# A change to a kernel

A Trainium2 kernel in raw Bass. Each change is traced through the code before it is run; then its result is given, and at the end why.

## The inputs

From the reference program:

~~~python
D_MODEL = 1024
BATCH = 1
SEQ = 1024
DEPTH = 1
HEAD_DIM = 64
BLOCK_Q = 128
NORM_EPS = 1e-6
NEG_INF = -1e30
ATTN_SCALE = HEAD_DIM ** -0.5
SWA_HEADS = 4
SWA_KV_HEADS = 2
SWA_GROUP = SWA_HEADS // SWA_KV_HEADS
SWA_WINDOW = 128
FOX_HEADS = 4
SB_HEADS = 4
DSA_HEADS = 4
IDX_HEADS = 4
IDX_DIM = 64
IDX_SCALE = IDX_DIM ** -0.5
DSA_TOPK_MAX = 256
T5_BUCKETS = 32
T5_MAX_DISTANCE = 128
T5_HEADS = SWA_HEADS + DSA_HEADS
N_BRANCHES = 4
BRANCH_WIDTH = 4 * HEAD_DIM
N_GROUPS = 4
EXPERTS_PER_GROUP = 8
N_EXPERTS = N_GROUPS * EXPERTS_PER_GROUP
EXPERT_FF = 512
TOP_K_IN_GROUP = 2
MOE_BLOCK = 128
IN_COLS = sum(IN_SPLITS)
kernel_name = 'hybrid_gated_swa_fox_stickbreak_dsa_hmoe'
_drawn_inputs = setup_inputs
def setup_inputs(seed: int = 0) -> dict:
    key = jax.random.key(seed)
    ks = jax.random.split(key, 17)
    f32 = jnp.float32
    nrm = lambda k, shp: jax.random.normal(k, shp, f32)
    return {
        'x': nrm(ks[0], (BATCH, SEQ, D_MODEL)),
        'norm_mix_g': 1.0 + 0.02 * nrm(ks[1], (DEPTH, D_MODEL)),
        'w_in': nrm(ks[2], (DEPTH, D_MODEL, IN_COLS)) * D_MODEL ** -0.5,
        'forget_bias': jax.random.uniform(ks[3], (DEPTH, FOX_HEADS), f32, 1.0, 5.0),
        'attn_sinks': 0.5 * nrm(ks[4], (DEPTH, SWA_HEADS)),
        'qk_gain': 1.0 + 0.02 * nrm(ks[5], (DEPTH, 3, 2, HEAD_DIM)),
        'w_branch': nrm(ks[6], (DEPTH, N_BRANCHES, BRANCH_WIDTH, D_MODEL)) * BRANCH_WIDTH ** -0.5,
        'w_out': nrm(ks[7], (DEPTH, D_MODEL, D_MODEL)) * D_MODEL ** -0.5,
        't5_table': 0.5 * nrm(ks[8], (T5_BUCKETS, T5_HEADS)),
        'norm_ffn_g': 1.0 + 0.02 * nrm(ks[9], (DEPTH, D_MODEL)),
        'w_router_group': nrm(ks[10], (DEPTH, D_MODEL, N_GROUPS)) * D_MODEL ** -0.5,
        'b_router_group': 0.01 * nrm(ks[11], (DEPTH, N_GROUPS)),
        'w_router_expert': nrm(ks[12], (DEPTH, D_MODEL, N_EXPERTS)) * D_MODEL ** -0.5,
        'b_router_expert': 0.01 * nrm(ks[13], (DEPTH, N_EXPERTS)),
        'w_expert_up': nrm(ks[14], (DEPTH, N_EXPERTS, D_MODEL, 2 * EXPERT_FF)) * D_MODEL ** -0.5,
        'w_expert_down': nrm(ks[15], (DEPTH, N_EXPERTS, EXPERT_FF, D_MODEL)) * EXPERT_FF ** -0.5,
    }
def setup_inputs(seed=0):
    import zlib
    import numpy as np
    out = dict(_drawn_inputs(seed))
    spreads = {}
    factors = {'attn_sinks': 200.0, 'qk_gain': 4.021, 'b_router_group': 10.437, 'b_router_expert': 3.004}
    for name, (base, spread) in spreads.items():
        noise = np.random.default_rng([zlib.crc32(name.encode()), seed]).standard_normal(out[name].shape)
        drawn = base * np.exp(spread * noise) if base else spread * noise
        out[name] = jnp.asarray(drawn.astype(out[name].dtype))
    for name, factor in factors.items():
        out[name] = (out[name] * factor).astype(out[name].dtype)
    return out
~~~

## The kernel

This version passes the check below. Parts that the changes do not touch are left out, as marked.

~~~python
from contextlib import ExitStack, contextmanager
import numpy as np
import concourse.bass as bass
from concourse import mybir
ALU = mybir.AluOpType
ACT = mybir.ActivationFunctionType
AX = mybir.AxisListType.X
F32 = mybir.dt.float32
FR = mybir.dt.float32r
BF16 = mybir.dt.bfloat16
I32 = mybir.dt.int32
U32 = mybir.dt.uint32
# ... lines 13 to 15 left out
KC = D // P
NT = T // P
# ... lines 18 to 54 left out
def multiply(pe, out, lhs, rhs, after_first=None):
    for k, ((a_hi, a_lo), (b_hi, b_lo)) in enumerate(zip(lhs, rhs)):
# ... lines 57 to 99 left out
class GateStream:
    def __init__(self, nc, c, sem):
        sb = lambda n, s, d=F32: c.enter_context(nc.sbuf_tensor(n, s, d))
        self.raw = [sb(f"gs_raw{s}", [P, KC * P]) for s in range(3)]
# ... lines 104 to 116 left out
def project(nc, a, ident, hT, stream, selm, sel_at, qkh, qkl, vtok):
# ... lines 118 to 121 left out
    with ExitStack() as c:
        sb = lambda n, s, d=F32: c.enter_context(nc.sbuf_tensor(n, s, d))
        sem = c.enter_context(semaphores(nc))
        raw, wh, wl = stream.raw, stream.wh, stream.wl
# ... lines 126 to 187 left out
        def parts_of(p):
            if p >= V_PIECES:
                c = p - V_PIECES
                return flat(wh[c % 2][:, :, :]), flat(wl[c % 2][:, :, :]), raw[p % 3][:, :]
            if p < 4:
                return flat(vh[:, 2 * p:2 * p + 2, :]), flat(vl[:, 2 * p:2 * p + 2, :]), raw[p % 3][:, :]
            j = (p - 4) * 4
            return flat(vh1[:, j:j + 4, :]), flat(vl1[:, j:j + 4, :]), raw[p % 3][:, 0:4 * V1]
        @block.sync
        def _(sp):
# ... lines 198 to 201 left out
            def load(p):
# ... lines 203 to 212 left out
                sp.dma_start(raw[p % 3][:, 0:n], src).then_inc(w_loaded[p % 3], 16)
# ... lines 214 to 244 left out
            for k in range(QK_CHUNKS):
# ... lines 246 to 248 left out
                if k == IDX_Q + 1:
                    sp.wait_ge(stored, 32 * (IDX_Q + 2))
                    sp.wait_ge(v_multiplied, 2 * NT)
                    for part, qk in enumerate((qkh, qkl)):
# ... lines 253 to 261 left out
        def _(pool):
# ... lines 263 to 276 left out
            def low(p):
                pool.wait_ge(w_high, p + 1)
                hi, lo, src = parts_of(p)
                pool.tensor_tensor(lo, src, hi.bitcast(F32), ALU.subtract).then_inc(w_low, 1)
            for p in range(pieces):
                low(p)
        @block.scalar
        def _(act):
# ... lines 285 to 295 left out
            def high(p):
# ... lines 297 to 340 left out
            for t in range(NT - 2):
                if t < 4:
                    high(t)
# ... lines 344 to 348 left out
            for n in range(2 * NT):
                v_out(n)
                if n in after_v:
                    high(after_v[n])
            high(V_PIECES + 2)
            for ck in range(1, QK_CHUNKS + 1):
# ... lines 355 to 360 left out
                if ck >= 2:
                    high(V_PIECES + ck + 1)
# ... lines 363 to 373 left out
        def _(dve):
# ... lines 375 to 379 left out
            def h_lo(t):
                dve.wait_ge(h_high, t + 1)
                hi, lo = (n[:, :, t * P:(t + 1) * P] for n in hT)
                dve.tensor_tensor(lo, pt[t % 2][:, :, :], hi.bitcast(F32), ALU.subtract).then_inc(h_low, 1)
# ... lines 384 to 407 left out
            def out_low(k):
                dve.wait_ge(o_high, k + 1)
                dve.tensor_tensor(ol[:, :], ob[:, :], oh[:, :].bitcast(F32), ALU.subtract).then_inc(o_low, 1)
# ... lines 411 to 423 left out
            def pick_round():
# ... lines 425 to 431 left out
                for j, acc in enumerate(accs):
                    dve.wait_ge(picked, n - 1 + j)
                    dve.max(top8[j][:, :], acc).then_inc(picked, 1)
                for j, acc in enumerate(accs):
# ... lines 436 to 462 left out
        def _(pe):
# ... lines 464 to 541 left out
            for k in range(2, QK_CHUNKS):
                first = (k - FIRST_UNIT_CHUNK) * 4
                hooks = [{}, {}]
                for n, u in enumerate(range(first, first + 4)):
# ... lines 546 to 551 left out
def select_and_gate(nc, a, hT, stream, slots, selm, sel_at, qkh, qkl, gatesT, crow, t5line):
    with ExitStack() as c:
# ... lines 554 to 570 left out
        raw, wh, wl = stream.raw, stream.wh, stream.wl
# ... lines 572 to 600 left out
        def _(sp):
            def load(k):
                sp.wait_ge(w_low, GATE_PIECE + k - 2)
                sp.dma_start(raw[place(k)][:, :], a["w_gate"][k]).then_inc(w_loaded[place(k)], 16)
# ... lines 605 to 608 left out
            for part, qk in enumerate((qkh, qkl)):
# ... lines 610 to 631 left out
        def _(pool):
# ... lines 633 to 639 left out
            def low(k):
                pool.wait_ge(w_high, GATE_PIECE + k + 1)
                w2 = wh[side(k)][:, :, :].rearrange("p k n -> p (k n)")
                pool.tensor_tensor(wl[side(k)][:, :, :].rearrange("p k n -> p (k n)"), raw[place(k)][:, :],
                                   w2.bitcast(F32), ALU.subtract).then_inc(w_low, 1)
            low(2)
            low(3)
            pool.wait_ge(lines_out, 2)
            pool.dma_start(t5line.rearrange("v h n -> h v n"), lines[:, :, :]).then_inc(lines_stored, 16)
            low(4)
# ... lines 650 to 654 left out
            low(5)
            low(6)
# ... lines 657 to 663 left out
            low(7)
            low(8)
# ... lines 666 to 668 left out
            low(9)
            low(10)
# ... lines 671 to 673 left out
            low(11)
# ... lines 675 to 678 left out
            for k in range(12, NG):
                low(k)
            pool.wait_ge(c_stored, 112)
        @block.scalar
        def _(act):
# ... lines 684 to 689 left out
            def high(k):
                act.wait_ge(w_loaded[place(k)], raw_count(k))
                act.wait_ge(gated, k * 2 - 2)
                act.activation(wh[side(k)][:, :, :], raw[place(k)][:, :].rearrange("p (k n) -> p k n", k=KC),
# ... lines 694 to 702 left out
            for k in range(NG):
                if k + 2 < NG:
                    high(k + 2)
                sigmoid(k)
        @block.vector
        def _(dve):
# ... lines 709 to 720 left out
            dve.tensor_tensor(fb[:, :], fb[:, :], fa[:, :], ALU.subtract).then_inc(f_dve, 1)
# ... lines 722 to 726 left out
            dve.tensor_tensor(fhl[:, 1, :], fg[:, :], f32(fhl[:, 0, :]), ALU.subtract).then_inc(f_dve, 1)
# ... lines 728 to 732 left out
            for number, pair in enumerate(PICK_PAIRS):
                pick_rounds = TOPK // 8
                accs = [selm[:, sel_at[i]:sel_at[i] + i + 1, :].rearrange("p b k -> p (b k)") for i in pair]
                if number == 0:
                    pick_rounds -= EARLY_ROUNDS
                    dve.sem_inc(picked, 2)
                else:
                    for i in pair:
# ... lines 741 to 743 left out
                with dve.Fori(0, pick_rounds) as rnd:
                    for j, acc in enumerate(accs):
# ... lines 746 to 748 left out
                    for j, acc in enumerate(accs):
# ... lines 750 to 757 left out
                if number == 1:
# ... lines 759 to 764 left out
                    for h in range(NH):
                        half = slice(h % 2 * BAND, (h % 2 + 1) * BAND)
                        dve.tensor_scalar(slots.t5[:, NH + h, :], tp[2 + h // 2][:, half], slots.far[:, h:h + 1], None,
                                          ALU.subtract).then_inc(tiles_made, 1)
# ... lines 769 to 816 left out
class HeadSlots:
# ... lines 818 to 833 left out
    def add(self, nc, c, numbers):
# ... lines 835 to 837 left out
        for s in range(2):
            for n, made in enumerate(self.parts.values()):
# ... lines 840 to 865 left out
def mix(nc, a, ident, lg, slots, selm, sel_at, oh_at, oh, ol, qkh, qkl, vtok, crow, gatesT, out, h2d, landed):
# ... lines 867 to 869 left out
    groups, first_group, key_end, o_group = [], [], [], {}
    def add_o_group(u, w):
        H, i = ATT_UNITS[w]
        if H % 2 == 1 and i % 4 == 3:
            o_group[H // 2, i // 4] = len(groups)
# ... lines 875 to 890 left out
    with ExitStack() as c:
# ... lines 892 to 928 left out
        ROW = 4 * T
# ... lines 930 to 935 left out
        class Split:
            def __init__(self, name, high_at, low_at):
                self.raw = over(f"{name}_raw", [P, T], low_at)
                self.high = over(f"{name}_high", [P, T], high_at, FR)
                self.low = over(f"{name}_low", [P, T], low_at, FR)
        wb = [Split("mg_wb0", keep_at[0], keep_at[1]), Split("mg_wb1", slots.t5_at, slots.t5_at + ROW)]
        slot_2 = slots.shared_at[1]
        wo = [Split(f"or_wo{k}", at, at + ROW) for k, at in enumerate((t_at, slot_2, slot_2 + 2 * ROW, x_at, pT_at, v_at))]
        wo += wb
# ... lines 945 to 971 left out
        wb_high = sem("mg_wb_high")
        wb_low = sem("mg_wb_low")
# ... lines 974 to 977 left out
        wo_high = sem("or_wo_high")
        wo_low = sem("or_wo_low")
# ... lines 980 to 1018 left out
            return t[u % 2] if kind_of(u) == "swa" else x[u % 2]
        def o_parts(g):
            pair, half, _ = groups[g][2]
            H = 2 * pair
            chunk = 2 * branch[HEADS[H][0]] + HEADS[H][1] // 2
            return [part_[:, chunk, half * HALF:(half + 1) * HALF] for part_ in (oh, ol, o_raw)]
        last_of = lambda kind: (KINDS.index(kind) + 1) * PER_KIND - 1
        @block.sync
        def _(sp):
            def load_v(kind):
                first, last = v_head(kind, 0) * (HD + 1), (v_head(kind, NH - 1) + 1) * (HD + 1)
                place, h = v_place[kind]
                at = h * (HD + 1)
                sp.dma_start(place[:, :, at:at + last - first], vtok[:, first:last].rearrange("(b p) d -> p b d", p=P)).then_inc(v_loaded[kind], 16)
            def load_wb(k):
                sp.dma_start(wb[k % 2].raw[:, :], a["w_br"][k].rearrange("p k n -> p (k n)") if len(a["w_br"].shape) == 4
                             else a["w_br"][k]).then_inc(wb_loaded[k % 2], 16)
            def load_gate(n):
                k, j = divmod(n, NB)
                sp.dma_start(gt[n % 4], gatesT[k * 4 + ORDER[j]]).then_inc(g_loaded[n % 4], 16)
            def load_wo(k):
                sp.dma_start(wo[k].raw[:, :], a["w_out"][:, k, :]).then_inc(wo_loaded[k], 16)
            def load_x(tile):
                sp.dma_start(xt[tile % 2][:, :], x_in[tile]).then_inc(x_loaded[tile % 2], 16)
            load_v(KINDS[0])
            sp.wait_ge(slots.zeroed, 8)
            load_head(sp, slots, 2, qkh, qkl, crow)
            load_head(sp, slots, 3, qkh, qkl, crow)
            load_v(KINDS[1])
            for H in range(len(HEADS)):
                if H + 4 < len(HEADS):
                    after(sp, logits, (H + 1) * NT - 1)
                    load_head(sp, slots, H + 4, qkh, qkl, crow)
                if H == 2:
                    load_v(KINDS[2])
                if H == 5:
                    after(sp, shaped, last_of("sb"))
                    load_wb(0)
                    after(sp, summed, last_of("sb"))
                    load_v(KINDS[3])
                if H == 9:
                    after(sp, shaped, last_of("dsa"))
                    for n in range(4):
                        load_gate(n)
            after(sp, shaped, last_of("swa"))
            load_wb(1)
            after_keys(sp, turned, last_of("swa"))
            load_wo(0)
            after(sp, summed, N - 1)
            load_wo(1)
            for n in range(4, NP):
                k, j = divmod(n, NB)
                if j == 0 and k + 1 < KC:
                    sp.wait_ge(multiplied, n)
                    load_wb(k + 1)
                sp.wait_ge(gated, n - 3)
                load_gate(n)
                if j == 1 and k + 1 <= 5:
                    load_wo(k + 1)
            sp.wait_ge(multiplied, NP - NB)
            load_wo(6)
            sp.wait_ge(multiplied, NP)
            load_wo(7)
            sp.dma_start(gcol[:, :], a["ffn_gain_cols"]).then_inc(small_loaded, 16)
            sp.dma_start(br[:, :], a["b_router"].to_broadcast([P, 36])).then_inc(small_loaded, 16)
            load_x(0)
            load_x(1)
            sp.dma_start(wr[:, :, :], a["w_router"]).then_inc(small_loaded, 16)
            sp.dma_start(g[:, :], a["norm_ffn_g"].to_broadcast([P, D])).then_inc(small_loaded, 16)
            for tile in range(NT):
                s = tile % 2
                sp.wait_ge(x2_made, tile + 1 + (tile == LAST))
                if tile + 2 < NT:
                    load_x(tile + 2)
                sp.dma_start(tiles(out)[tile], x2[s][:, :]).then_inc(x2_stored[s], 16)
                sp.wait_ge(h2_made, tile + 1)
                sp.dma_start(tiles(h2d)[tile], h2[s][:, :]).then_inc(h2_stored[s], 16)
        @block.gpsimd
        def _(pool):
            slots.zero(pool, (2, 3))
# ... lines 1099 to 1108 stand in the diff
                W = len(keys(u)) * P
                after(act, logits, u)
                if u % PER_KIND >= 2:
                    act.wait_ge(scanned, u % PER_KIND - 1)
                act.activation(t[u % 2][:, 0:W], s_ps[u % 2][:, 0:W], ACT.Sigmoid, scale=-1.0).then_inc(soft, 1)
            def weigh(u):
                kind, W = kind_of(u), len(keys(u)) * P
                done = weighed[u // PER_KIND]
                nm = negmax[u % 4][:, 0:1]
                after(act, shaped, u)
                if kind == "dsa":
                    act.activation(x[u % 2][:, 0:W], x[u % 2][:, 0:W], ACT.Exp, bias=nm, scale=-1.0).then_inc(done, 1)
                    return
                after_keys(act, turned, u - 2)
                if kind == "fox":
                    act.activation(x[u % 2][:, 0:W], s_ps[u % 2][:, 0:W], ACT.Exp, bias=nm).then_inc(done, 1)
                else:
                    act.activation(t[u % 2][:, BAND - W:BAND + 1], x[u % 2][:, BAND - W:BAND + 1], ACT.Exp, bias=nm,
                                   scale=-1.0, accum_out=den[u % 4][:, :]).then_inc(done, 1)
            def copy_turned(g, u):
                _, b, n = groups[g]
                done = copied[groups[g][0] // PER_KIND]
                after_group(act, turned, g)
                if b is None:
                    hi, _, raw = o_parts(g)
                    act.activation(hi, flat(t_ps[g % 2]), ACT.Copy)
                    act.activation(raw, flat(t_ps[g % 2]), ACT.Copy).then_inc(done, 1)
                    return
                if b == 0:
                    after(act, summed, u - 2)
                act.activation(pT[u % 2][:, b:b + n, :], t_ps[g % 2][:, 0:n, :], ACT.Copy).then_inc(done, 1)
            def wb_hi(k):
                act.wait_ge(wb_loaded[k % 2], 16 * (k // 2 + 1))
                if k >= 2:
                    act.wait_ge(multiplied, NB * (k - 1))
                act.activation(wb[k % 2].high[:, :], wb[k % 2].raw[:, :], ACT.Copy).then_inc(wb_high, 1)
            def wo_hi(k):
                act.wait_ge(wo_loaded[k], 16)
                act.activation(wo[k].high[:, :], wo[k].raw[:, :], ACT.Copy).then_inc(wo_high, 1)
            table = lambda kind: "sigmoid_and_others" if kind == "sb" else "natural_log_exp_and_others"
            act.preload_act_table_set(table(KINDS[0]))
            for u in range(N + 2):
                if 1 <= u <= N and kind_of(u - 1) != "sb":
                    weigh(u - 1)
                if 0 < u < N and table(kind_of(u)) != table(kind_of(u - 1)):
                    act.preload_act_table_set(table(kind_of(u)))
                if u < N and kind_of(u) == "sb":
                    soften(u)
                if u >= 2:
                    for n in range(first_group[u - 2], first_group[u - 1]):
                        copy_turned(n, u - 2)
                if u == 12 * NT + 4:
                    wb_hi(0)
                if u == 13 * NT + 1:
                    wb_hi(1)
                if u == 14 * NT + 1:
                    wo_hi(0)
            copy_turned(len(groups) - 1, N)
            for k in range(KC):
                if 2 <= k + 1 < KC:
                    wb_hi(k + 1)
                if k == KC - 1:
                    wo_hi(6)
                if k + 1 <= 5:
                    wo_hi(k + 1)
            wo_hi(7)
            def square(tile, cols, total, made_):
                act.wait_ge(x2_made, made_)
                act.activation(junk[:, cols], x2[tile % 2][:, cols], ACT.Square, accum_out=total).then_inc(squared, 1)
            def invert(tile, total, scale, bias):
                act.activation(ls[:, tile:tile + 1], total, ACT.Ln, scale=scale, bias=bias).then_inc(rooted, 1)
                act.wait_ge(rooted, tile + 1)
                act.activation(rs[:, tile:tile + 1], ls[:, tile:tile + 1], ACT.Exp, scale=-0.5).then_inc(inverted, 1)
            def copy(tile, k0, k1, n):
                act.wait_ge(x2_turned, n)
                if tile >= 2:
                    act.wait_ge(routed, tile - 1)
                act.activation(hT[tile % 2][:, k0:k1, :], tp[:, k0 * P:k1 * P].rearrange("p (k n) -> p k n", n=P),
                               ACT.Copy).then_inc(hT_made, 1)
            for tile in range(LAST):
                square(tile, slice(0, D), ss[:, tile:tile + 1], tile + 1)
                act.wait_ge(squared, tile + 1)
                invert(tile, ss[:, tile:tile + 1], 1.0 / D, EPS)
                copy(tile, 0, KC, tile + 1)
            square(LAST, slice(0, HALF), ss[:, LAST:LAST + 1], NT)
            copy(LAST, 0, KC // 2, NT)
            square(LAST, slice(HALF, D), ss[:, NT:NT + 1], NT + 1)
            act.wait_ge(squared, NT + 1)
            act.wait_ge(half_mean, 1)
            invert(LAST, ss[:, NT:NT + 1], 1.0 / D, ss[:, LAST:LAST + 1])
            copy(LAST, KC // 2, KC, NT + 1)
        @block.vector
        def _(dve):
            chain = Chain(dve_chain)
            def bias_and_peak(out, scores, bias, start, peak):
                return dve.tensor_tensor_reduce(out, scores, bias, -1.0, start, ALU.add, ALU.min, peak)
            def shape(u):
                H, i = ATT_UNITS[u]
                kind, h = HEADS[H]
                W = len(keys(u)) * P
                S, X = s_ps[u % 2], x[u % 2]
                peak = negmax[u % 4][:, :]
                done = shaped[u // PER_KIND]
                if kind == "fox":
                    after(dve, logits, u)
                    dve.tensor_reduce(peak, S[:, 0:W], AX, ALU.max, negate=True).then_inc(done, 1)
                    return
                if kind == "sb":
                    if u % PER_KIND == 0:
                        dve.wait_ge(made, 2)
                    dve.wait_ge(soft, u % PER_KIND + 1)
                    if u % PER_KIND >= 2:
                        after(dve, shaped, u - 2)
                    from_newest = t[u % 2][:, 0:W][:, ::-1]
                    dve.tensor_tensor_scan(keep[u % 2][:, T - W:T][:, ::-1], from_newest, from_newest, 1.0,
                                           ALU.mult, ALU.min).then_inc(scanned, 1)
                    after_keys(dve, turned, u - 2)
                    dve.wait_ge(scanned, u % PER_KIND + 1)
                    dve.tensor_tensor(X[:, 0:W], keep[u % 2][:, T - W + 1:T + 1], keep[u % 2][:, T - W:T],
                                      ALU.subtract).then_inc(done, 1)
                    return
                after_keys(dve, turned, u - 2)
                if kind == "swa":
                    if i < 2:
                        chain.did(dve.tensor_copy(X[:, BAND:BAND + 1], slots.sink_neg[:, h:h + 1]))
                    after(dve, logits, u)
                    bias_and_peak(X[:, BAND - W:BAND], S[:, 0:W], slots.t5[:, h, BAND - W:], slots.sink_neg[:, h:h + 1],
                                  peak).then_inc(done, 1)
                    return
                T5 = slots.t5[:, NH + h, :]
                after(dve, logits, u)
                if i < 2:
                    bias_and_peak(X[:, 0:W], S[:, 0:W], T5[:, BAND - W:], -PICKED, peak).then_inc(done, 1)
                    return
                n0 = W - BAND
                sel = selm[:, sel_at[i]:sel_at[i] + i + 1, :].rearrange("p b k -> p (b k)")
                chain.did(dve.tensor_tensor(X[:, n0:W], S[:, n0:W], T5, ALU.add))
                chain.did(bias_and_peak(X[:, 0:n0], S[:, 0:n0], sel[:, 0:n0], -PICKED, part[u % 2][:, :]))
                chain.wait(dve)
                bias_and_peak(X[:, n0:W], X[:, n0:W], sel[:, n0:W], part[u % 2][:, 0:1], peak).then_inc(done, 1)
            def finish(u):
                H, i = ATT_UNITS[u]
                kind, h = HEADS[H]
                O = o_ps[u % 2]
                pair = H // 2
                place = o[:, i, H % 2 * HD:(H % 2 + 1) * HD]
                done = finished[u // PER_KIND]
                after(dve, summed, u)
                if i % 4 == 0 and H % 2 == 0 and pair:
                    after_group(dve, turned, o_group[pair - 1, i // 4])
                if kind == "sb":
                    dve.tensor_copy(place, O[:, 0:HD]).then_inc(done, 1)
                    return
                total = den[u % 4][:, :] if kind == "swa" else O[:, HD:HD + 1]
# ... lines 1263 to 1276 stand in the diff
                if tile >= 2:
                    dve.wait_ge(projected, tile - 1)
                dve.wait_ge(added, (NB - 1) * k1)
                here = merged[:, k0:k1, tile * P:(tile + 1) * P]
                dve.tensor_scalar(mh[s][:, k0:k1, :], here, 1.0, None, ALU.mult).then_inc(m_high, 1)
                part_count[0] += 1
                dve.wait_ge(m_high, part_count[0])
                dve.tensor_tensor(ml[s][:, k0:k1, :], here, mh[s][:, k0:k1, :].bitcast(F32), ALU.subtract).then_inc(m_low, 1)
            for u in range(N + 3):
                if u < N:
# ... lines 1287 to 1298 stand in the diff
                dve.wait_ge(g_loaded[n % 4], 16 * (n // 4 + 1))
                dve.wait_ge(multiplied, n + 1)
                if j == 0:
                    dve.tensor_tensor(total, s_ps[n % 2][:, :], gt[n % 4], ALU.mult).then_inc(gated, 1)
                    continue
                m = k * (NB - 1) + j - 1
                if m >= 2:
                    dve.wait_ge(added, m - 1)
                dve.tensor_tensor(tmp[m % 2], s_ps[n % 2][:, :], gt[n % 4], ALU.mult).then_inc(gated, 1)
                dve.wait_ge(gated, n + 1)
# ... lines 1309 to 1325 stand in the diff
            def add_x(tile, cols, n):
                s = tile % 2
                dve.wait_ge(projected, n)
                dve.wait_ge(x_loaded[s], 16 * (tile // 2 + 1))
                if tile >= 2:
                    dve.wait_ge(x2_stored[s], 16 * (tile // 2))
                    dve.wait_ge(squared, tile - 1)
                    dve.wait_ge(x2_turned, tile - 1)
                    dve.wait_ge(h2_made, tile - 1)
                dve.tensor_tensor(x2[s][:, cols], yp[s][:, cols], xt[s][:, cols], ALU.add).then_inc(x2_made, 1)
            def norm(tile):
                s = tile % 2
                dve.wait_ge(inverted, tile + 1)
                dve.wait_ge(x2_made, tile + 1 + (tile == LAST))
                if tile >= 2:
                    dve.wait_ge(h2_stored[s], 16 * (tile // 2))
                dve.scalar_tensor_tensor(h2[s][:, :], x2[s][:, :], rs[:, tile:tile + 1], g[:, :], ALU.mult, ALU.mult).then_inc(h2_made, 1)
            def log(tile):
                dve.wait_ge(routed, tile + 1)
                dve.scalar_tensor_tensor(lg[:, tile, :], lp[tile % 2][:, 0:36], rs[:, tile:tile + 1], br[:, :], ALU.mult,
                                         ALU.add).then_inc(logged, 1)
            for tile in range(LAST):
                if tile:
                    log(tile - 1)
                add_x(tile, slice(0, D), tile + 1)
                if tile + 2 < NT:
                    parts(tile + 2)
                norm(tile)
            log(LAST - 1)
            add_x(LAST, slice(0, HALF), NT)
            dve.wait_ge(squared, NT)
            dve.tensor_scalar(ss[:, LAST:LAST + 1], ss[:, LAST:LAST + 1], 1.0 / D, EPS, ALU.mult, ALU.add).then_inc(half_mean, 1)
            add_x(LAST, slice(HALF, D), NT + 1)
            norm(LAST)
            log(LAST)
        @block.tensor
        def _(pe):
            def score(u):
                H, i = ATT_UNITS[u]
                kind, h = HEADS[H]
                s = H % SLOTS_QK
                if i == 0:
                    pe.wait_ge(slots.loaded[s], loads_of(H))
                after_scores_read(pe, u - 2)
                k0 = keys(u)[0] * P
                W = len(keys(u)) * P
                second = slots.qc[s] if kind == "fox" else slots.q[s]
                for f in range(0, W, HALF):
                    n = min(HALF, W - f)
                    masked = kind in ("fox", "sb") and f + n == W
                    if masked:
                        mask = slots.causal if kind == "fox" else slots.strict
                        pe.matmul(s_ps[u % 2][:, W - P:W], slots.identb[:, :], mask[:, :],
                                  start=True, stop=False, skip_group_check=True)
                    for j, (q, k) in enumerate(((slots.q[s], slots.kh[s]), (second, slots.kl[s]))):
                        last = pe.matmul(s_ps[u % 2][:, f:f + n], q[:, i * P:(i + 1) * P], k[:, k0 + f:k0 + f + n],
                                         start=(j == 0 and not masked), stop=(j == 1), skip_group_check=masked)
                last.then_inc(logits[u // PER_KIND], 1)
            def turn(u):
                after(pe, shaped if kind_of(u) == "sb" else weighed, u)
                first = BAND - len(keys(u)) * P if kind_of(u) == "swa" else 0
                for g in range(first_group[u], key_end[u]):
                    _, b, n = groups[g]
                    after_group(pe, copied, g - 2)
                    for j in range(n):
                        at = first + (b + j) * P
                        last = pe.transpose(t_ps[g % 2][:, j, :], weights_of(u)[:, at:at + P], ident[:, :])
                    last.then_inc(turned[u // PER_KIND], 1)
                for g in range(key_end[u], first_group[u + 1]):
                    turn_o(g)
            def turn_o(g):
                u, _, (pair, half, w) = groups[g]
                after(pe, finished, w)
                after_group(pe, copied, g - 2)
                for j in range(4):
                    last = pe.transpose(t_ps[g % 2][:, j, :], o[:, half * 4 + j, :], ident[:, :])
                last.then_inc(turned[u // PER_KIND], 1)
            def apply(u):
                H, i = ATT_UNITS[u]
                kind, h = HEADS[H]
# ... lines 1406 to 1410 left out
                values, first = v_place[kind]
                f = (first + kv_head(kind, h)) * (HD + 1)
                width = HD + 1 if kind in ("fox", "dsa") else HD
                for j, kb in enumerate(ks):
                    last = pe.matmul(o_ps[u % 2][:, 0:width], pT[u % 2][:, j, :], values[:, kb, f:f + width],
# ... lines 1416 to 1426 left out
            def branch_product(n):
                k, j = divmod(n, NB)
                b = ORDER[j]
                if j == 0:
                    pe.wait_ge(wb_low, k + 1)
# ... lines 1432 to 1437 left out
                weights = [(wb[k % 2].high[:, at:at + P], wb[k % 2].low[:, at:at + P]) for at in (2 * b * P, (2 * b + 1) * P)]
# ... lines 1439 to 1448 left out
            def partial(tile, k, h, first, final):
# ... lines 1450 to 1452 left out
                pe.matmul(bank, mh[s][:, k, :], wo[k].high[:, cols], start=first, stop=False)
                pe.matmul(bank, mh[s][:, k, :], wo[k].low[:, cols], start=False, stop=False)
                return pe.matmul(bank, ml[s][:, k, :], wo[k].high[:, cols], start=False, stop=final)
# ... lines 1456 to 1472 left out
            for tile in range(LAST):
# ... lines 1474 to 1482 left out
                for k in range(KC):
                    if tile == 0:
                        pe.wait_ge(wo_low, k + 1)
# ... lines 1486 to 1511 left out
class WeightRing:
    def __init__(self, nc, c, sem):
        sb = lambda n, s, d=F32: c.enter_context(nc.sbuf_tensor(n, s, d))
        self.raw = [sb(f"ex_raw{g}", [P, PAIR, D]) for g in range(RAW)]
# ... lines 1516 to 1525 left out
def load_pair(sp, a, ring, slot, e, j):
# ... lines 1527 to 1529 left out
    sp.dma_start(ring.raw[slot][:, :, :], src[:, k:k + PAIR, :]).then_inc(ring.w_loaded[slot], 16)
def split_high(act, ring, slot, r):
    act.activation(ring.wh[r][:, :, :], ring.raw[slot][:, :, :], ACT.Copy).then_inc(ring.w_high, 1)
def split_low(dve, ring, slot, r):
    dve.tensor_tensor(ring.wl[r][:, :, :], ring.raw[slot][:, :, :], ring.wh[r][:, :, :].bitcast(F32),
                      ALU.subtract).then_inc(ring.w_low, 1)
def route_and_experts(nc, a, ident, lg, eblk, pairs, slots, h2d, out, ring, landed):
    with ExitStack() as c:
# ... lines 1538 to 1559 left out
        before = sb("rt_before", [P, P], BF16)
# ... lines 1561 to 1571 left out
        number = sb("rt_number", [P, NT, 2], BF16)
# ... lines 1573 to 1672 left out
        def _(dve):
# ... lines 1674 to 1697 left out
            step(dve.tensor_tensor(gs[:, :, :], g, bc(m0[:, :, :], G4), ALU.subtract))
# ... lines 1699 to 1710 left out
            step(dve.tensor_tensor(ratio[:, :, :], m2[:, :, :], m1[:, :, :], ALU.subtract))
# ... lines 1712 to 1720 left out
            step(dve.tensor_tensor(base[:, :], bend[:, :], nblk[:, :], ALU.subtract))
# ... lines 1722 to 1764 left out
            def low(b, s, j, skipped=0):
                dve.wait_ge(w_high, position(b, j) + 1 - skipped)
                split_low(dve, ring, place(s, j), place(s, j) % RING)
            def x_lo(b, s):
                dve.wait_ge(x_high, b + 1)
                dve.tensor_tensor(xl[s][:, :, :], xp[:, :, :], xh[s][:, :, :].bitcast(F32), ALU.subtract).then_inc(x_low, 1)
# ... lines 1771 to 1774 left out
            def a_lo(b):
                dve.wait_ge(a_high, b + 1)
                dve.tensor_tensor(al[:, :, :], ap_[:, :, :], ah[:, :, :].bitcast(F32), ALU.subtract).then_inc(a_low, 1)
# ... lines 1778 to 1787 left out
            low(0, 0, 0)
            gate_up(0, position(0, 0))
            low(0, 0, 1)
            low(0, 0, 2)
            dve.wait_ge(planned, 1)
            n = trips(dve)
            with dve.Fori(0, n) as it:
                for s in range(2):
                    b = it * 2 + s
                    low(b, s, 3)
                    a_lo(b)
                    low(b, s, 4)
                    low(b, s, 5)
                    x_lo(b + 2, s)
                    low(b + 1, 1 - s, 0)
                    gate_up(b + 1, position(b, UP_PAIRS))
                    low(b + 1, 1 - s, 1)
                    low(b + 1, 1 - s, 2)
            low(n * 2, 0, 3)
            a_lo(n * 2)
            low(n * 2, 0, 4)
            low(n * 2, 0, 5)
            gate_up(n * 2 + 1, position(n * 2, UP_PAIRS))
            for j in range(UP_PAIRS, PAIRS):
                low(n * 2 + 1, 1, j, SKIPPED)
            a_lo(n * 2 + 1)
        @block.gpsimd
        def _(pool):
# ... lines 1816 to 1832 left out
            const(pool.iota(number[:, :, 0], pattern=[[0, NT]], base=-P, channel_multiplier=1, **F))
            const(pool.iota(number[:, :, 1], pattern=[[P, NT]], base=P - T, channel_multiplier=0, **F))
# ... lines 1835 to 1919 left out
        def _(act):
# ... lines 1921 to 1933 left out
            def high(b, s, j, loads):
# ... lines 1935 to 1955 left out
            high(0, 0, 0, 16)
            silu(0)
            high(0, 0, 1, 16)
            high(0, 0, 2, 16)
            act.wait_ge(planned, 1)
            n = trips(act)
            with act.Fori(0, n) as it:
                for s in range(2):
                    b = it * 2 + s
                    high(b, s, 3, loads(it, s))
                    a_hi(b)
                    high(b, s, 4, loads(it, s))
                    high(b, s, 5, loads(it, s))
                    x_hi(b + 2, s)
                    high(b + 1, 1 - s, 0, loads(it + s, 1 - s))
                    silu(b + 1)
                    high(b + 1, 1 - s, 1, loads(it + s, 1 - s))
                    high(b + 1, 1 - s, 2, loads(it + s, 1 - s))
                    scale(b, s, it, position(b, PAIRS))
            high(n * 2, 0, 3, loads(n, 0))
            a_hi(n * 2)
            high(n * 2, 0, 4, loads(n, 0))
            high(n * 2, 0, 5, loads(n, 0))
# ... lines 1979 to 1987 left out
        def _(pe):
# ... lines 1989 to 2003 left out
            def sum_ids(b):
                for k in range(2):
                    pe.wait_ge(d, marks["at_spot", b, k])
                    for t in range(NT):
                        last = pe.matmul(ids_ps[:, b, :], at_spot[k][:, t, :], number[:, t, :],
# ... lines 2009 to 2025 left out
            def products(r, banks, left, k0, j, last_pair, made=None):
                hi, lo = left
                for i in range(PAIR):
                    k = k0 + i
                    final = last_pair and i == PAIR - 1
                    for h, bank in enumerate(banks):
# ... lines 2032 to 2074 left out
def lay_out(inputs):
# ... lines 2076 to 2090 left out
    for m, (q, k) in enumerate(((SWA_Q, SWA_K), (FOX_Q, FOX_K), (DSA_Q, DSA_K))):
# ... lines 2092 to 2132 left out
~~~

## The check

Each version is built for the chip and then run in the instruction-level simulator with its race detector on. The run must end, and the outputs must be finite and agree with the reference within bounds. A version can fail by a data race, a semaphore race, a deadlock, NaN or inf, wrong values, a read of memory that it has not written, or a refusal by the build. The simulator fills memory that was never written with NaN and refuses most reads of bytes that still belong to an earlier tile.

## Change 1, to the kernel above

~~~diff
--- before.py
+++ after.py
@@ -1099,10 +1099,28 @@
             pool.wait_ge(slots.zeroed, 8)
             for s in range(2):
                 pool.memset(keep[s][:, T:T + 1], 1.0).then_inc(made, 1)
-            for n in o_group.values():
+            def low_part(pair):
+                return pool.tensor_tensor(pair.low[:, :], pair.raw[:, :], pair.high[:, :].bitcast(F32), ALU.subtract)
+            def wb_lo(k):
+                pool.wait_ge(wb_high, k + 1)
+                low_part(wb[k % 2]).then_inc(wb_low, 1)
+            def wo_lo(k):
+                pool.wait_ge(wo_high, k + 1)
+                low_part(wo[k]).then_inc(wo_low, 1)
+            for number, n in enumerate(o_group.values()):
                 after_group(pool, copied, n)
                 hi, lo, raw = o_parts(n)
                 pool.tensor_tensor(lo, raw, hi.bitcast(F32), ALU.subtract).then_inc(o_low, 1)
+                if number in (11, 12):
+                    wb_lo(number - 11)
+                if number == 13:
+                    wo_lo(0)
+            for k in range(2, KC):
+                if k < KC - 1:
+                    wo_lo(k - 1)
+                wb_lo(k)
+            for k in range(KC - 2, KC):
+                wo_lo(k)
         @block.scalar
         def _(act):
             def soften(u):
@@ -1263,14 +1281,6 @@
                 chain.did(dve.reciprocal(rden[u % 2][:, :], total))
                 chain.wait(dve)
                 dve.tensor_scalar(place, O[:, 0:HD], rden[u % 2][:, 0:1], None, ALU.mult).then_inc(done, 1)
-            def low_part(pair):
-                return dve.tensor_tensor(pair.low[:, :], pair.raw[:, :], pair.high[:, :].bitcast(F32), ALU.subtract)
-            def wb_lo(k):
-                dve.wait_ge(wb_high, k + 1)
-                low_part(wb[k % 2]).then_inc(wb_low, 1)
-            def wo_lo(k):
-                dve.wait_ge(wo_high, k + 1)
-                low_part(wo[k]).then_inc(wo_low, 1)
             part_count = [0]
             def parts(tile, k0=0, k1=KC):
                 s = tile % 2
@@ -1287,12 +1297,6 @@
                     shape(u)
                 if u >= 3:
                     finish(u - 3)
-                if u == 13 * NT:
-                    wb_lo(0)
-                if u == 14 * NT:
-                    wb_lo(1)
-                if u == 15 * NT:
-                    wo_lo(0)
             for n in range(NP):
                 k, j = divmod(n, NB)
                 total = merged[:, k, :]
@@ -1309,17 +1313,9 @@
                 if m:
                     dve.wait_ge(added, m)
                 dve.tensor_tensor(total, total, tmp[m % 2], ALU.add).then_inc(added, 1)
-                if j == 2 and 2 <= k + 1 < KC:
-                    wb_lo(k + 1)
-                if j == 1 and k in (2, 4, 6):
-                    wo_lo(k // 2)
                 if j == 2 and k == KC - 1:
                     parts(0, 0, KC - 1)
-            wo_lo(4)
             parts(0, KC - 1, KC)
-            wo_lo(5)
-            wo_lo(6)
-            wo_lo(7)
             parts(1)
             dve.wait_ge(small_loaded, 64)
             dve.tensor_tensor(wr[:, :, :], wr[:, :, :], gcol[:, :].unsqueeze(2).to_broadcast([P, KC, P]), ALU.mult).then_inc(scaled, 1)
~~~

### Trace

1. Inventory.
- Hunk 1 (`@block.gpsimd` of `mix`): adds `low_part`, `wb_lo`, `wo_lo` on the Pool queue. The `o_group` loop gains `number`. It issues `wb_lo(0)`, `wb_lo(1)` and `wo_lo(0)` after entries 11, 12 and 13, and a tail holds the rest. It touches `wb[*]`, `wo[*]`, `wb_high`, `wo_high`, `wb_low`, `wo_low`.
- Hunk 2: removes the three helpers from the vector block.
- Hunk 3: removes `wb_lo(0)`, `wb_lo(1)`, `wo_lo(0)` from DVE's unit loop at u = 104, 112, 120.
- Hunk 4: removes `wb_lo(k + 1)`, `wo_lo(k // 2)` and `wo_lo(4)` to `wo_lo(7)`. The `parts` calls stay.

2. Legality of the Pool instruction. The operands are `pair.raw`, `pair.high.bitcast(F32)` and `pair.low`, all made by `over(...)` at addresses shared with SBUF buffers (`keep_at`, `slots.t5_at`, `t_at`, `slot_2`, `x_at`, `pT_at`, `v_at`). GpSimd may not touch PSUM, and none of these is a PSUM tile. The same form, `pool.tensor_tensor(lo, raw, hi.bitcast(F32), ALU.subtract)`, already runs with an FR output. No storage is added.

3. Does the in-place form matter? `Split` puts `raw` and `low` both at `low_at`, both `[P, T]` with 4-byte elements. Each element is read and written at its own address, and `high` is a different row. Core k handles its own 16 partitions, so no core reads another's output. The overlap is exact, with no shift.

4. Coverage of indices, with KC = 1024/128 = 8. The loop entries give wb 0, wb 1, wo 0. The tail `for k in range(2, KC)` gives k=2: wo 1, wb 2; k=3: wo 2, wb 3; k=4: wo 3, wb 4; k=5: wo 4, wb 5; k=6: wo 5, wb 6; k=7: wb 7 only. The last loop gives wo 6, wo 7. Each piece appears once in ascending order, so `wb_low` and `wo_low` both end at 8, and count k+1 still means piece k is ready.

5. Does Pool's order match ACT's? After its unit loop ACT runs k=0: wo 1; k=1: wb 2, wo 2; k=2: wb 3, wo 3; k=3: wb 4, wo 4; k=4: wb 5, wo 5; k=5: wb 6; k=6: wb 7; k=7: wo 6; then wo 7. Pool runs wo 1, wb 2, wo 2, wb 3, wo 3, wb 4, wo 4, wb 5, wo 5, wb 6, wb 7, wo 6, wo 7. The sequences are identical, so Pool never waits for a high part that ACT issues after one Pool still owes.

6. First entries: can Pool block attention? Entries of `o_group` are pair 0 half 0 up to pair 7 half 1, 16 in all. Entry 11 is head 11's second half, 12 is head 13's first, 13 is head 13's second. Pool then waits `wb_high` 1, 2 and `wo_high` 1, from ACT at u = 12*8+4 = 100, 13*8+1 = 105 and 14*8+1 = 113. Up to those points ACT's printed waits are on `logits`, `scanned`, `shaped`, `turned`, `summed`, `wb_loaded` and `wo_loaded`, none raised by this Pool code. `copy_turned` waits for no `o_low`. The SP loads behind them wait on `shaped` and `turned`, behind SP's earlier waits on `logits` and `summed`. Pool may idle between entries, but no printed attention step waits for it. The line where PE waits for `o_low` is left out; the delayed entries 14 and 15 depend only on `copied` and the three high parts.

7. Steady cycle, first trips. At n=4 SP waits `multiplied` 4, which needs `wb_low` 1, then loads wb 2. At n=5 it waits `gated` 2 and loads wo 2. At n=8 it waits `multiplied` 8, needing `wb_low` 2, and loads wb 3. PE product n=8 needs `wb_low` 3. Pool reaches it after wo 1, which SP loaded after `summed` N-1, before n=4. No cycle.

8. Middle and last trips. Pool's wb 4 stands behind wo 3. SP loads wo 3 at n=9 and wb 4 at n=12, so wo 3 cannot depend on wb 4. Wb 6 (n=20) stands behind wo 5 (n=17). Wb 7 is loaded at n=24 after `multiplied` 24, which needs `wb_low` 6. Wo 6 needs `multiplied` 28 (`wb_low` 7) and wo 7 needs `multiplied` 32 (`wb_low` 8). Pool does wb 7 before both. PE's `wo_low, k + 1` comes after the products. The chain runs to its end.

9. Reuse of the buffers: can SP overwrite a row while Pool still reads or writes it? `load_wb(2)` overwrites wb 0's raw/low after `multiplied` 4. Those products waited `wb_low` 1, which Pool's instruction raises itself, so its read and write are complete. ACT's rewrite of `high` has `act.wait_ge(multiplied, NB * (k - 1))`; for k=2 that is 4, the same closure. For k=7 it is 24, after wb 5's products n=20 to 23. Wo 6 and wo 7 reuse the rows after 28 and 32. Every edge passes through a completion semaphore.

10. Initial contents. Wb 0 lies on `keep`, read by DVE in "sb" shapes. SP waits `shaped` for the last sb unit, ACT waits `wb_loaded`, Pool waits `wb_high`. Wb 1 lies on `slots.t5` and follows the last swa shape. Wo 0 lies on `t` and follows the last swa transposes. Pool's own write of `keep[s][:, T:T + 1]` was seen by DVE through `made`, and DVE's read precedes the load. Wo 1 onward follows `summed` N-1, so score, weight and value readers are finished. Moving the subtract loses nothing that only DVE program order supplied here.

11. Waits that leave DVE: `wb_high` 1..8 and `wo_high` 1..8. What follows them on DVE? `parts(1)` used to come after `wo_high` 8. It now comes after `multiplied` 32 at n=31 and `added`. `parts(0, 0, KC - 1)` already wrote its own `mh[0]` and `ml[0]` without `wo_high` 8. The addresses of `mh[1]`, `ml[1]` are left out, so an overlap with a row ACT is still splitting cannot be checked; those weight rows stay live for tile 0 products, which argues against such a placement. The `wr` scaling waits `small_loaded` 64, and SP issued those loads after `multiplied` NP. `add_x` waits `projected`, which follows all eight `wo_low`.

12. Semaphore writers. After the change `wb_low` and `wo_low` are raised only by Pool; no DVE increment remains in printed code. The chained `part_count` and `chain` counters never counted the removed instructions. No helper call remains in the vector block, so no name is undefined.

13. Values. The subtract has the same operands and fp32 arithmetic, and the same number of pieces reaches PE. DVE and GpSimd share a port pair, and the contention is a lock that costs time, not data.

14. Weighing. No fault is found on the printed lines. The riskiest new access is Pool's in-place write of `wb[k % 2].low` against SP's next load; `sp.wait_ge(multiplied, n)`, behind PE's `pe.wait_ge(wb_low, k + 1)`, closes it. The residual doubt is the unseen placement of `mh[1]`/`ml[1]` and the left-out `o_low` wait. The forecast is that the version passes.

Verdict before the run: it passes the check (chance of passing: 90 in 100).

### Result

The version passed the check.

## Why change 1 passed

A near version failed with a data race:

~~~text
RaceCondition: Single-core race (core 0)
READ(mg_wb0_raw_5060) without proper synchronization with prior op WRITE(mg_wb0_low_5062) which is Pool instruction #135, but this READ is only synchronized with Pool instructions through #134.
Prior Instruction I-5410 :  PL TensorTensor wait:S[or_wo_high]>=7 out=[dt.float32r@mg_wb0_low_5062_set:[[1024, 128], [1, 1024]]] in=[dt.float32@mg_wb0_raw_5060_set:[[1024, 128], [1, 1024]], dt.float32@mg_wb0_high_5061_set:[[1024, 128], [1, 1024]]] op=AluOpType.subtract  update:S[or_wo_low]++1
[cut]
~~~

From that version to this one:

~~~diff
--- before.py
+++ after.py
@@ -1117,8 +1117,9 @@
                     wo_lo(0)
             for k in range(2, KC):
-                wo_lo(k - 1)
+                if k < KC - 1:
+                    wo_lo(k - 1)
                 wb_lo(k)
-            wo_lo(6)
-            wo_lo(7)
+            for k in range(KC - 2, KC):
+                wo_lo(k)
         @block.scalar
         def _(act):
~~~

The easiest place to break is the tail of the Pool queue. `wo += wb` makes `wo[6]` the same storage as `wb[0]`, and `Split` puts `raw` and `low` at one address, so `low_part` is in place and may run only once per loaded piece.

`if k < KC - 1:` keeps that. At k=7 Pool issues only `wb_lo(7)`; the last loop then issues `wo_lo(6)` and `wo_lo(7)`.

The near version called `wo_lo(k - 1)` at k=7 too, then `wo_lo(6)` again. The message gives the prior write as Pool #135, waiting `or_wo_high` >= 7 and writing `mg_wb0_low`. That is the first `wo_lo(6)`, which puts `wb_lo(6)` at #134. The reader is not named; likely it is the second `wo_lo(6)`. Its wait leads through `wo_hi(6)`, `load_wo(6)` and `multiplied` 28 back to `wb_low` 7, raised by `wb_lo(6)`, which matches "through #134".

If that is the reader, the message shows that the checker does not take Pool program order alone as ordering this read after the earlier Pool write. By the code, the repeat would also subtract `high` twice and carry `wo_low` to 9 (not run). Here each piece has one increment, so PE's `pe.wait_ge(wo_low, k + 1)` names the right piece.

On a chip. No chip run of this version is shown, and a pass in the simulator leaves that open.

The trace in hindsight. The forecast was right. Step 4 decided it: it ran the tail, found "k=7: wb 7 only" and each piece once. Steps 5 and 8 add that Pool's order equals ACT's and that wb 7 comes before wo 6 and wo 7. The pass settles for the checker step 11's doubt about where `mh[1]` and `ml[1]` lie and step 6's about PE's left-out `o_low` wait. Both steps rested on left-out lines there. Step 3 saw the in-place form but did not say that a second call would spoil it.

To carry over. When in-place subtracts move to the Pool queue in a new loop, list every call by index across the loop and its tail: each piece must appear exactly once, since a repeat reads the earlier call's output with no wait on that call's completion and shifts the completion count.
